# A change to a kernel

A Trainium2 kernel in raw Bass. Each change is traced through the code before it is run; then its result is given, and at the end why.

## The inputs

From the reference program:

~~~python
D_MODEL = 1024
BATCH = 1
SEQ = 256
DEPTH = 2
HEAD_DIM = 64
ATTN_SCALE = HEAD_DIM ** -0.5
ROPE_THETA = 10000.0
Q_BLOCK = 128
NEG_INF = -1e30
NORM_EPS = 1e-6
A_HEADS = D_MODEL // (4 * HEAD_DIM)
A_KV_HEADS = max(1, A_HEADS // 2)
A_WINDOW = 128
B_HEADS = D_MODEL // (4 * HEAD_DIM)
B_KV_HEADS = 1
CMP_STRIDE = 16
CMP_LEN = 2 * CMP_STRIDE
CMP_HIDDEN = 4 * HEAD_DIM
SLC_LEN = 64
SLC_TOPK = 16
NSA_WINDOW = 512
SLC_FORCED_SCORE = 1e9
C_HEAD_DIM = 128
C_HEADS = D_MODEL // (2 * C_HEAD_DIM)
CONV_WIDTH = 4
GDN_CHUNK = 64
D_FF_RAW = -(-8 * D_MODEL // 3)
D_FF = -(-D_FF_RAW // 256) * 256
A_Q = A_HEADS * HEAD_DIM
A_KV = A_KV_HEADS * HEAD_DIM
B_Q = B_HEADS * HEAD_DIM
B_KV = B_KV_HEADS * HEAD_DIM
B_GATES = 3 * B_HEADS
C_QK = C_HEADS * C_HEAD_DIM
MIX_WIDTH = A_Q + B_Q + C_QK
IN_SPLITS = (A_Q, A_KV, A_KV, B_Q, B_KV, B_KV, B_KV, B_KV, B_KV, B_KV, B_GATES, 3 * C_QK, C_QK, C_HEADS, C_HEADS)
IN_WIDTH = sum(IN_SPLITS)
N_HEADS = 16
A_HEADS_2 = 8
def setup_inputs(seed=0):
    out = dict(first_inputs(seed))
    for name, value in second_inputs(seed + 1).items():
        if name != "x":
            out[name + "_2"] = value
    return out
def setup_inputs(seed=0):
    import zlib
    import numpy as np
    out = dict(_drawn_inputs(seed))
    spreads = {}
    factors = {'attn_sinks': 5.828,
     'cmp_pe_k': 8.0,
     'cmp_pe_v': 3.861,
     'idx_k_norm_2': 3.211,
     'ffn_norm_2': 2.752,
     'conv_b_2': 2.769,
     'final_norm_2': 2.835}
    for name, (base, spread) in spreads.items():
        noise = np.random.default_rng([zlib.crc32(name.encode()), seed]).standard_normal(out[name].shape)
        drawn = base * np.exp(spread * noise) if base else spread * noise
        out[name] = jnp.asarray(drawn.astype(out[name].dtype))
    for name, factor in factors.items():
        out[name] = (out[name] * factor).astype(out[name].dtype)
    return out
~~~

## The kernel

This version passes the check below. Parts that the changes do not touch are left out, as marked.

~~~python
import concourse.bass as bass
from concourse import mybir
from contextlib import ExitStack
F32 = mybir.dt.float32
F32R = mybir.dt.float32r
ALU = mybir.AluOpType
ACT = mybir.ActivationFunctionType
AX = mybir.AxisListType
P = 128
S = 256
QT = S // P
D = 1024
KT = D // P
# ... lines 14 to 16 left out
DFF = 2816
FT = DFF // P
CH = 512
HALF = KT * CH // 2
AHEAD = 3
ADA_L = 6 * D // CH
ADA = L1 * ADA_L
ADA_FIRST = 2 * D // CH
SLOTS = 3
# ... lines 26 to 40 left out
BIAS_W = 384
# ... lines 42 to 46 left out
CN = dict(cos=(0, 256), sin=(256, 256), ident=(512, 128), rot=(640, 128), ones=(768, 128), halves=(896, 128),
# ... lines 48 to 50 left out
CNW = 2894
class Chain:
    def __init__(self, eng, sem):
        self.eng, self.sem, self.n = eng, sem, 0
    def mark(self, ins):
        self.n += 1
        ins.then_inc(self.sem, 1)
    def wait(self):
        self.eng.wait_ge(self.sem, self.n)
    def __call__(self, ins):
        self.mark(ins)
        self.wait()
def hybrid_then_mixture(nc, xT, c, vec1, vec2, consts, dist, table, ada, w_mix, w_tok, w_cmp, w_out, w_gu, w_dn,
                        even_in, even_tail, odd_in, w_o2, w_up2, w_dn2, y, bias_dram,
                        bias_wide):
    phases = {}
# ... lines 67 to 69 left out
    ada_at = []
    KINDS = dict(columns=((2, 4), (1, 2, 3, 4)), tokens=((1, 3), (2, 3)), rows=((1, 3), (2, 3)),
                 down=((1, 2), (2,)), tail=((1, 4), (2, 3, 4)), compress=((), ()))
    def phase(name, kinds, size=HALF, ada_after=()):
        ph = phases[name] = dict(n0=count["chunk"], e0=count["event"], t0=count["tile"], u0=len(halves), chunks=len(kinds),
                                 at=[], kinds=kinds, tile_event=[])
        for j, kind in enumerate(kinds):
            ends, tiles = KINDS[kind]
            e, n = count["event"], count["chunk"]
            ph["at"].append(n)
            halves.extend((n, part, size, e + end) for part, end in enumerate(ends))
            ph["tile_event"].extend(e + t for t in tiles)
            count["event"] += ends[-1] if ends else 1
            chunk_end.append(("event", count["event"]))
            count["chunk"] += 1
            if j in ada_after:
                ada_chunks(1)
        count["tile"] = ph["t0"] + len(ph["tile_event"])
        ph["u1"] = len(halves)
    def ada_chunks(n):
        for _ in range(n):
            ada_at.append(count["chunk"])
# ... lines 92 to 107 stand in the diff
    phase("up0", UP)
    phase("down0", DOWN, FT * P // 2)
    phase("odd", ["columns"] * 4 + ["tokens"] * 2)
    phase("o1", OUT)
    phase("up1", UP)
    phase("down1", DOWN, FT * P // 2)
    late = [u for l in range(L1) for u in range(phases[f"out{l}"]["u0"], phases[f"out{l}"]["u0"] + AHEAD)]
    norm_input = [None, "out0", "dn0", "out1", "dn1", None, "o0", "down0", "o1", "down1"]
    in_place = 4
    split_norms = [n for n in range(len(norm_input) - 1) if n != in_place]
    norm_end = [KT * (n + 1 - (n >= in_place)) for n in range(len(norm_input))]
    ctx = ExitStack()
    with ctx:
        def sb(name, shape):
            return ctx.enter_context(nc.sbuf_tensor(name, shape, F32))
        def sem(name):
            return ctx.enter_context(nc.semaphore(name))
        first_byte = (nc.sbuf_base + 31) // 32 * 32
        ring = sb("ring", [P, SLOTS, KT * CH])
# ... lines 127 to 130 left out
        sizes = dict(ring=4 * SLOTS * KT * CH, h=4 * KT * S, mix=4 * KT * S, lg=4 * DEPTH * NG * S)
        x = sb("x", [P, KT, S])
        v1 = sb("v1", [P, L1, V1W])
        v2 = sb("v2", [P, 2, V2W])
        cn = sb("cn", [P, CNW])
        c_in = sb("c_in", [P, KT])
        c_silu = sb("c_silu", [P, KT])
        table_sb = sb("table_sb", [33, 16])
# ... lines 139 to 160 left out
        h_lo = split_part("h_lo", "h", 0, KT, S)
        mix_lo = split_part("mix_lo", "mix", 0, KT, S)
        hi_T = split_part("hi_T", "lg", 0, KT, S)
        w_hi = split_part("w_hi", "arena", 6656, AHEAD, HALF)
        act_lo = split_part("act_lo", "arena", 0, FT, S)
        act_hi = split_part("act_hi", "arena", 12800, FT, S)
        def view(at, *shape):
            size = 1
            for n in shape:
                size *= n
            flat = arena[:, at:at + size]
            if len(shape) == 1:
                return flat
            if len(shape) == 2:
                return flat.rearrange("p (a b) -> p a b", a=shape[0])
            return flat.rearrange("p (a b c) -> p a b c", a=shape[0], b=shape[1])
# ... lines 177 to 185 left out
        act_T = view(0, FT, S)
        cv = view(FT * S, 2, 2, S)
# ... lines 188 to 207 left out
        dist_sb = view(21056, 2, BIAS_W)[0:33]
        tab_rows = view(21824, 2, BIAS_W)[0:16]
# ... lines 210 to 216 stand in the diff
        wi = view(6400, QT, 16)
        max8 = view(6432, 8)
# ... lines 219 to 224 stand in the diff
        def vec_b(l, name):
            at, n = V2[name]
            return v2[:, l, at:at + n]
        def const(name):
            at, n = CN[name]
            return cn[:, at:at + n]
        ident = const("ident")
        upper = const("upper")
        def over(ap, n):
            return ap.rearrange("p (a m) -> p a m", a=1).to_broadcast([ap.shape[0], n, ap.shape[1]])
# ... lines 235 to 240 stand in the diff
        gemm_freed = sem("gemm_freed")
        c_ready = sem("c_ready")
        x_ready = sem("x_ready")
        acc_ready = sem("acc_ready")
        mod_ready = sem("mod_ready")
        mod_read = sem("mod_read")
        sq_ready = sem("sq_ready")
        ssq_ready = sem("ssq_ready")
        std_ready = sem("std_ready")
# ... lines 250 to 257 left out
        h_ready = sem("h_ready")
# ... lines 259 to 317 left out
        dve_chain = sem("dve_chain")
# ... lines 319 to 388 left out
        def _(sp):
            sp.dma_start(c_in[:, :], c).then_inc(c_loaded, 16)
            def load(n, src, size):
                if n >= SLOTS:
                    kind, value = chunk_end[n - SLOTS]
                    sp.wait_ge(gemm_ready if kind == "event" else acc_ready, value)
                sp.dma_start(ring[:, n % SLOTS, 0:size], src).then_inc(slot_in[n % SLOTS], 16)
            def load_phase(name, src, per_chunk, size):
                ph = phases[name]
                n0, e0, chunks = ph["n0"], ph["e0"], ph["chunks"]
                turns = (chunks - SLOTS) // SLOTS if per_chunk else 0
                for j in range(min(SLOTS, chunks)):
                    load(n0 + j, src[j], size)
                if turns > 1:
                    with sp.Fori(0, turns) as i:
                        for j in range(SLOTS):
                            sp.wait_ge(gemm_ready, i * (SLOTS * per_chunk) + e0 + per_chunk * (j + 1))
                            sp.dma_start(ring[:, (n0 + j) % SLOTS, 0:size].rearrange("p (a n) -> p a n", a=1),
                                         src[bass.ds(i * SLOTS + SLOTS + j, 1)].rearrange("a p n -> p a n"))\
                                .then_inc(slot_in[(n0 + j) % SLOTS], 16)
                    done = SLOTS * (turns + 1)
                else:
                    done = min(SLOTS, chunks)
                for j in range(done, chunks):
                    load(n0 + j, src[j], size)
            full = KT * CH
            def load_ada(m):
# ... lines 416 to 428 stand in the diff
                    if j % 2 == 0:
# ... lines 430 to 449 stand in the diff
            sp.wait_ge(gemm_freed, phases["even"]["t0"])
            for a in range(2):
                skewed = bass.AP(tensor=bias_wide.tensor, offset=a * 16 * P * BIAS_W + P - 1,
                                 ap=[[BIAS_W - 1, P], [P * BIAS_W, 16], [1, S]])
                sp.dma_start(bias2[:, a, :, :], skewed).then_inc(bias_in, 16)
            for j in range(SLOTS, phases["even"]["chunks"]):
                load(phases["even"]["n0"] + j, even_in[j], full)
            load(phases["tail"]["n0"], even_tail, KT * TAILW)
            load_phase("o0", w_o2[0], 0, full)
            load_phase("up0", w_up2[0], 4, full)
            load_phase("down0", w_dn2[0], 2, FT * P)
            load_phase("odd", odd_in, 0, full)
            load_phase("o1", w_o2[1], 0, full)
            load_phase("up1", w_up2[1], 4, full)
            load_phase("down1", w_dn2[1], 2, FT * P)
            sp.wait_ge(h_ready, norm_end[-1])
            sp.dma_start(y, h[:, :, :]).then_inc(y_out, 16)
            sp.wait_ge(y_out, 16)
        @block.tensor
        def _(pe):
            def chunk_in(n):
                pe.wait_ge(slot_in[n % SLOTS], 16 * (n // SLOTS + 1))
# ... lines 472 to 479 left out
            def split_half(u, cols):
                n, part, size, _ = halves[u]
                hi = w_hi[:, u % AHEAD, 0:size].rearrange("p (k n) -> p k n", n=cols)
                lo = w_lo[:, n % SLOTS, part * size:(part + 1) * size].rearrange("p (k n) -> p k n", n=cols)
# ... lines 484 to 491 left out
            def channel_tile(out, w, col, src, k0=0, ks=KT, first=None):
                (wh, wl), (xh, xl) = w, src
                for k in range(ks):
                    if first is not None:
                        pe.wait_ge(h_ready, first + k + 1)
                    last = three(out, (wh[:, k, col:col + P], wl[:, k, col:col + P]), (xh[:, k0 + k, :], xl[:, k0 + k, :]),
                                 k0 + k == 0, k0 + k == KT - 1)
                return last
            def token_tile(out, w, lo, hi, src, qt, k0=0, ks=KT):
                (wh, wl), (xh, xl) = w, src
# ... lines 502 to 506 left out
            def columns_chunk(name, nn, j, src, first=None, after=None):
                for part in range(2):
                    u = phases[name]["u0"] + 2 * nn + part
                    half_in(u)
                    w = split_half(u, CH // 2)
                    for m in range(2):
                        t = j + 2 * part + m
                        tile_free(name, t)
                        channel_tile(bank[:, t % 4, 0:S], w, m * P, src, first=first if t == 0 else None)\
                            .then_inc(gemm_ready, 1)
                        if after:
                            after(t)
            def tokens_chunk(name, nn, j):
                for part in range(2):
                    u = phases[name]["u0"] + 2 * nn + part
                    half_in(u)
                    w = split_half(u, CH // 2)
                    for qt in range(QT):
                        if part == 0:
                            tile_free(name, j + qt)
                        last = token_tile(bank[:, (j + qt) % 4, CH // 2 * part:CH // 2 * (part + 1)], w, 0, CH // 2,
                                          (hi_T, h_lo), qt)
                        if part == 1 or qt == QT - 1:
                            last.then_inc(gemm_ready, 1)
            def norm_sums(n):
                for k in range(KT):
                    if k % 2 == 0:
                        pe.wait_ge(sq_ready, 4 * n + k // 2 + 1)
                    last = nc.tensor.matmul(bank[:, 7, 0:S], const("ones"), h[:, k, :],
                                            start=(k == 0), stop=(k == KT - 1))
                last.then_inc(ssq_ready, 1)
            def modulations(m0, m1):
                for m in range(m0, m1):
# ... lines 540 to 546 stand in the diff
                u0, u1 = stages[name]
                def scores(u):
# ... lines 549 to 578 left out
                for u in range(u0, u1):
                    if m_next and u in (u0 + 1, u0 + 2):
                        modulations(m_next + u - u0 - 1, m_next + u - u0)
# ... lines 582 to 585 left out
            def delta_net(l, m_next):
                g0 = 15 * l
                u_end = stages[f"hybrid{l}"][1]
                def group(j, srcs, done):
                    if j >= 4:
                        pe.wait_ge(gt_copied, done)
                    for i, src in enumerate(srcs):
                        last = nc.tensor.transpose(bank[:, j % 4, i * P:i * P + P], src, ident)
# ... lines 594 to 606 left out
                modulations(m_next, m_next + 1)
                pe.wait_ge(scaled, l + 1)
                lists = [[kb[:, 4 * cc + i, :] for i in range(4)] for cc in range(2)] \
                    + [[kn[:, 4 * cc + i, :] for i in range(4)] for cc in range(2)] \
# ... lines 611 to 622 stand in the diff
                        if lv:
                            pe.wait_ge(x_upd, l * 2 * LEVELS + 2 * (lv - 1) + half + 1)
# ... lines 625 to 666 left out
                    group(13 + cc, [o_n[:, GH * cc + i, :] for i in range(GH)], g0 + 13)
            def projection(name, done):
# ... lines 669 to 675 stand in the diff
                    for part in range(2):
                        pe.wait_ge(w_lo_ready, split + part)
# ... lines 678 to 684 stand in the diff
                    for j in range(SLOTS):
                        one(j, i * (2 * SLOTS) + u0 + 2 * j + 1, i * (4 * SLOTS) + t0 + 4 * j - 3)
                for j in range(SLOTS * turns, 11):
                    one(j, u0 + 2 * j + 1, t0 + 4 * j - 3)
# ... lines 689 to 696 stand in the diff
                            pe.wait_ge(hidden_ready, done - (5 if part == 0 else 0))
                        u = ph["u0"] + 2 * j + part
                        half_in(u)
                        wh, wl = split_half(u, P)
                        for k in range(FT // 2):
                            kk = FT // 2 * part + k
# ... lines 703 to 717 stand in the diff
                def rotate(j):
                    if 8 <= j < 14:
# ... lines 720 to 725 left out
                for nn in range(5):
                    if nn in (2, 4):
                        modulations(m + nn // 2 - 1, m + nn // 2)
                    columns_chunk(f"in{l}", nn, 4 * nn, (hi_T, h_lo), norm_end[n] - KT, rotate)
                tokens_chunk(f"in{l}", 5, 20)
                modulations(m + 2, m + 3)
                for qt in range(QT):
                    tile_free(f"tok{l}", qt)
                for part in range(2):
                    u = phases[f"tok{l}"]["u0"] + part
                    half_in(u)
                    for qt in range(QT):
                        last = token_tile(bank[:, (22 + qt) % 4, 0:TOKW], split_half(u, TOKW), 0, TOKW, (hi_T, h_lo), qt,
                                          KT // 2 * part, KT // 2)
                        if part == 1 or qt == QT - 1:
                            last.then_inc(gemm_ready, 1)
                pe.wait_ge(xpe_ready, 2 * (l + 1))
                for kv in range(2):
                    nn = phases[f"cmp{l}"]["n0"] + kv
                    chunk_in(nn)
                    w = ring[:, nn % SLOTS, :].rearrange("p (k n) -> p k n", k=CMP_PAIRS)
# ... lines 747 to 751 left out
                    last.then_inc(gemm_ready, 1)
# ... lines 753 to 763 left out
                pe.wait_ge(gemm_freed, phases[f"out{l}"]["t0"])
                attention(f"hybrid{l}", m + 3)
# ... lines 766 to 774 stand in the diff
            n += 1
            for l, name in enumerate(("even", "odd")):
                norm_sums(n)
                j = 0
                for nn, kind in enumerate(phases[name]["kinds"]):
# ... lines 780 to 782 left out
                    else:
                        columns_chunk(name, nn, j, (hi_T, h_lo), norm_end[n] - KT)
                        j += 4
                if l == 0:
                    tile_free("tail", 0)
                    for part in range(2):
# ... lines 789 to 791 left out
                        last = channel_tile(bank[:, 0, 0:S], w, 0, (hi_T, h_lo), KT // 2 * part, KT // 2)
                        if part == 1:
                            last.then_inc(gemm_ready, 1)
                        for qt in range(QT):
                            last = token_tile(bank[:, 1 + qt, 0:16], w, P, P + 16, (hi_T, h_lo), qt, KT // 2 * part, KT // 2)
                            if part == 1 or qt == QT - 1:
                                last.then_inc(gemm_ready, 1)
# ... lines 799 to 815 left out
                else:
                    pe.wait_ge(gemm_freed, phases["o1"]["t0"])
# ... lines 818 to 825 stand in the diff
        @block.scalar
        def _(act):
            ch = Chain(act, act_chain)
            def norm_squares(n):
                ph = phases[norm_input[n]] if norm_input[n] else None
                for j in range(4):
                    if ph:
                        each = (ph["u1"] - ph["u0"]) // 4
                        ahead = [ph["u0"] + each * j + i + AHEAD for i in range(each)]
                        for u in ahead if j < 3 else ahead[:-1]:
                            high(u)
                        act.wait_ge(gemm_freed, ph["t0"] + 2 * j + 2)
                    elif n:
                        act.wait_ge(x_ready, 2 * j + 2)
                    nc.scalar.activation(h[:, 2 * j:2 * j + 2, :], x[:, 2 * j:2 * j + 2, :], ACT.Square)\
                        .then_inc(sq_ready, 1)
                act.wait_ge(ssq_ready, n + 1)
                nc.scalar.activation(std[:, :], bank[:, 7, 0:S], ACT.Sqrt, bias=const("eps"), scale=1.0 / D)\
                    .then_inc(std_ready, 1)
                if ph:
                    high(ahead[-1])
            def norm_high(n, shift=None):
                for k in range(KT):
                    act.wait_ge(hn_ready, KT * split_norms.index(n) + k + 1)
                    if shift is None:
                        ins = nc.scalar.activation(hi_T[:, k, :], h[:, k, :], ACT.Copy)
                    else:
                        ins = nc.scalar.activation(hi_T[:, k, :], h[:, k, :], ACT.Identity, bias=shift[:, k:k + 1])
                    ins.then_inc(h_hi_ready, 1)
            def high(u, turn=None, late_now=False):
                if u >= len(halves) or (u in late and not late_now):
                    return
                n, part, size, _ = halves[u]
                slot, arrived = n % SLOTS, 16 * (n // SLOTS + 1)
                if part == 0:
                    act.wait_ge(slot_in[slot], arrived if turn is None else turn * 16 + arrived)
                if u >= AHEAD:
                    used = halves[u - AHEAD][3]
                    act.wait_ge(gemm_ready, used if turn is None else turn * (4 * SLOTS) + used)
                nc.scalar.activation(w_hi[:, u % AHEAD, 0:size], ring[:, slot, part * size:(part + 1) * size], ACT.Copy)\
# ... lines 866 to 869 left out
            def take(name, j, dst, src, func=ACT.Copy):
                act.wait_ge(gemm_ready, phases[name]["tile_event"][j])
                nc.scalar.activation(dst, src, func).then_inc(gemm_freed, 1)
# ... lines 873 to 896 left out
            def delta_net(l):
# ... lines 898 to 905 left out
                nc.scalar.activation(hi_T[:, 0:4, :], mix[:, 0:4, :], ACT.Copy).then_inc(mix_hi_ready, 1)
# ... lines 907 to 946 left out
                for cc in range(2):
# ... lines 948 to 950 left out
                    nc.scalar.activation(hi_T[:, 4:8, cs], ps, ACT.Copy).then_inc(mix_hi_ready, 1)
# ... lines 952 to 955 left out
            def hidden_high(j):
                at = slice(2 * j, 2 * j + 2) if isinstance(j, int) else bass.ds(j * 2, 2)
# ... lines 958 to 964 stand in the diff
            act.wait_ge(tab_copied, 2)
# ... lines 966 to 972 stand in the diff
                if l == 0:
                    for u in range(AHEAD):
# ... lines 975 to 994 left out
                act.wait_ge(gemm_ready, phases[f"cmp{l}"]["e0"] + 2)
# ... lines 996 to 1004 left out
                norm_squares(n + 1)
                norm_high(n + 1, mod[:, l, 24:32])
                ph = phases[f"gu{l}"]
                def gate_chunk(j, turn=None):
                    step = 0 if turn is None else turn * (4 * SLOTS)
                    chunk = j if turn is None else turn * SLOTS + j
                    for b in range(2):
                        act.wait_ge(gemm_ready, step + ph["e0"] + 4 * j + 2 * b + 1)
# ... lines 1013 to 1026 left out
            for l, name in enumerate(("even", "odd")):
# ... lines 1028 to 1077 left out
                def value_chunk(j, turn=None):
# ... lines 1079 to 1084 left out
                    for b in range(2):
                        act.wait_ge(gemm_ready, step + ph["e0"] + 4 * j + 2 * b + 2)
# ... lines 1087 to 1106 left out
        def _(dve):
            V = nc.vector
            ch = Chain(dve, dve_chain)
            def normalise(n, scale, out, sig):
                dve.wait_ge(std_ready, n + 1)
# ... lines 1112 to 1115 left out
            def norm_low(n, shift=None):
                for k in range(KT):
                    dve.wait_ge(h_hi_ready, KT * split_norms.index(n) + k + 1)
                    if shift is None:
                        ins = V.tensor_tensor(h_lo[:, k, :], h[:, k, :], hi_T[:, k, :].bitcast(F32), ALU.subtract)
                    else:
                        ins = V.scalar_tensor_tensor(out=h_lo[:, k, :], in0=h[:, k, :], scalar=shift[:, k:k + 1],
                                                     in1=hi_T[:, k, :].bitcast(F32), op0=ALU.add, op1=ALU.subtract)
                    ins.then_inc(h_ready, 1)
                if norm_input[n]:
                    low(phases[norm_input[n]]["u1"] - 1 + AHEAD)
            def low(u, turn=None, late_now=False):
                if u >= len(halves) or (u in late and not late_now):
                    return
                n, part, size, _ = halves[u]
# ... lines 1131 to 1189 left out
            def delta_net(l):
# ... lines 1191 to 1204 left out
                V.tensor_scalar(a, a, 1.0, None, ALU.add).then_inc(g_arg, 1)
# ... lines 1206 to 1229 left out
                ch.wait()
# ... lines 1231 to 1240 left out
                ch.mark(V.tensor_tensor(Dm, Dm, over(upper, NCH), ALU.mult))
                ch.mark(V.tensor_tensor(kbg, kb[:, GH:NCH], along(eg[:, GH:NCH], GD), ALU.mult))
                ch.mark(V.tensor_tensor(kd, kn[:, 0:GH], along(ekd[:, 0:GH], GD), ALU.mult))
                V.tensor_tensor(qd, qn[:, GH:NCH], along(eg[:, GH:NCH], GD), ALU.mult).then_inc(scaled, 1)
                ch.wait()
                for b in range(4):
                    dve.wait_ge(kq_ready, 4 * l + b + 1)
                    ps = bank[:, KQ_BANKS[b], :].rearrange("p (i a n) -> p i a n", i=2, a=2)
                    ch.mark(V.tensor_tensor(MT[:, 2 * b:2 * b + 2], ps[:, :, 0, :], Dm[:, 2 * b:2 * b + 2], ALU.mult))
                    ch.mark(V.tensor_tensor(QKT[:, 2 * b:2 * b + 2], ps[:, :, 1, :], Dm[:, 2 * b:2 * b + 2], ALU.mult))
                ch.wait()
# ... lines 1252 to 1273 left out
                V.tensor_reduce(out=small[:, 144:152], in_=sq_tok, op=ALU.add, axis=AX.X).then_inc(g_arg, 1)
                dve.wait_ge(g_fun, 5 * l + 5)
                ch(V.reciprocal(small[:, 152:160], small[:, 152:160]))
                for cc in range(2):
                    cs = slice(GH * cc, GH * cc + GH)
                    ps = bank[:, 4 + 2 * cc, :].rearrange("p (a n) -> p a n", a=4)
                    ch.mark(V.tensor_tensor(o_n[:, cs], ps, along(small[:, 152 + GH * cc:156 + GH * cc], GD), ALU.mult))
                ch.wait()
# ... lines 1282 to 1284 left out
                    mix_low(3 * l + cc + 2, slice(4, 8), slice(cc * P, cc * P + P))
            def residual(name, gate):
# ... lines 1287 to 1297 stand in the diff
                        dve.wait_ge(mod_read, 2)
                    dve.wait_ge(gemm_ready, ph["tile_event"][k])
                    ps = bank[:, k % 4, 0:S]
                    if gate is None:
                        ins = V.tensor_tensor(x[:, k, :], x[:, k, :], ps, ALU.add)
                    else:
                        ins = V.scalar_tensor_tensor(out=x[:, k, :], in0=ps, scalar=gate[:, k:k + 1], in1=x[:, k, :],
                                                     op0=ALU.mult, op1=ALU.add)
# ... lines 1306 to 1310 left out
            def weigh(m):
                at = ada_at[m]
                dve.wait_ge(slot_in[at % SLOTS], 16 * (at // SLOTS + 1))
# ... lines 1314 to 1320 stand in the diff
                                                 op0=ALU.mult, op1=ALU.add)
                    if k < KT - 1:
                        ch(ins)
                ins.then_inc(acc_ready, 1)
            def modulation(l, m0, m1):
                at = MOD_COL + 4 * ADA_L * l
                ch(V.tensor_tensor(mod[:, l, 4 * m0:4 * m1], bank[:, 7, at + 4 * m0:at + 4 * m1],
                                   vec(l, "ada_b")[:, 4 * m0:4 * m1], ALU.add))
            def norm_gain(l, part):
                return V.scalar_tensor_tensor(out=gain[:, l, part, :], in0=mod[:, l, 24 * part + 8:24 * part + 16],
                                              scalar=1.0, in1=vec(l, ("norm_mix", "norm_ffn")[part]),
                                              op0=ALU.add, op1=ALU.mult)
            V.memset(conv_in[:, :, 0:3], 0.0).then_inc(act_ready, 1)
            dve.wait_ge(act_ready, 1)
            dve.wait_ge(c_ready, 1)
            for m in range(ADA_FIRST):
                weigh(m)
            n = 0
            for l in range(L1):
# ... lines 1340 to 1346 stand in the diff
                    dve.wait_ge(mod_read, 1)
                normalise(n, gain[:, l, 0, :], h, hn_ready)
                norm_low(n, mod[:, l, 0:8])
                m = ADA_L * l + ADA_FIRST
                u0 = phases[f"in{l}"]["u0"]
# ... lines 1352 to 1366 stand in the diff
                    ch(V.tensor_tensor(tmp[:, 1, :], bank[:, 4 + t % 2, 0:S], const("sin"), ALU.mult))
                    V.tensor_tensor(rot[:, t, :], tmp[:, 0, :], tmp[:, 1, :], ALU.add).then_inc(rope_done, 1)
# ... lines 1369 to 1373 left out
                for kv, pe_name in enumerate(("pe_k", "pe_v")):
                    for two, rows in enumerate((LO, HI)):
                        base = raw[rows, 6 + kv, :].rearrange("p (n q a) -> p a q n", q=8, a=2)[:, two]
                        for hf in range(2):
                            last = V.tensor_tensor(
                                xpe[rows, kv, 8 * hf:8 * hf + 8, :], base[:, :, hf:hf + N_CMP],
                                along(vec(l, pe_name)[rows, 8 * hf:8 * hf + 8], N_CMP), ALU.add)
                    last.then_inc(xpe_ready, 1)
                cw = vec(l, "conv").rearrange("p (j t) -> p j t", j=4)
# ... lines 1383 to 1389 stand in the diff
                            ch.wait()
                        for t in range(4 * part, 4 * part + 4):
                            src, wt = conv_in[:, t, tap:tap + S], cw[:, tap, t:t + 1]
                            if tap == 0:
                                ins = V.tensor_scalar(conv[:, t, :], src, wt, None, ALU.mult)
                            else:
                                ins = V.scalar_tensor_tensor(out=conv[:, t, :], in0=src, scalar=wt, in1=conv[:, t, :],
                                                             op0=ALU.mult, op1=ALU.add)
                            if tap == 3 and t % 4 == 3:
                                ins.then_inc(conv_ready, 1)
                            else:
                                ch.mark(ins)
# ... lines 1402 to 1417 stand in the diff
                residual(f"out{l}", mod[:, l, 16:24])
                normalise(n + 1, gain[:, l, 1, :], h, hn_ready)
                norm_low(n + 1, mod[:, l, 24:32])
                ph = phases[f"gu{l}"]
                def gate_chunk(j, turn=None):
                    step = 0 if turn is None else turn * (4 * SLOTS)
                    tiles = 0 if turn is None else turn * (2 * SLOTS)
                    for b in range(2):
                        dve.wait_ge(sg_ready, tiles + FT * l + 2 * j + b + 1)
                        dve.wait_ge(gemm_ready, step + ph["e0"] + 4 * j + 2 * b + 2)
# ... lines 1428 to 1436 left out
                with dve.Fori(0, turns) as i:
                    for j in range(SLOTS):
# ... lines 1439 to 1446 stand in the diff
            low(phases["dn1"]["u1"] - 1 + AHEAD)
            n += 1
            for l, name in enumerate(("even", "odd")):
# ... lines 1450 to 1453 left out
                if l == 0:
# ... lines 1455 to 1459 left out
                    for i in range(QT * 4):
                        qt, g, w = i // 4, i % 4, P * (i // 4 + 1)
                        dve.wait_ge(ix_relu, i + 1)
                        for s in range(NG):
                            col = wi[:, qt, NG * g + s:NG * g + s + 1]
                            src = rel[:, i % 2, s, 0:w]
                            if g == 0 and s == 0:
                                ins = V.tensor_scalar(score[:, qt, 0:w], src, col, None, ALU.mult)
                            else:
                                ins = V.scalar_tensor_tensor(out=score[:, qt, 0:w], in0=src, scalar=col,
                                                             in1=score[:, qt, 0:w], op0=ALU.mult, op1=ALU.add)
# ... lines 1471 to 1475 left out
                        if g == 3:
                            mask = const("causal0") if qt == 0 else const("causal1")
                            ch(V.tensor_tensor(work[:, 0, 0:w], score[:, qt, 0:w], mask, ALU.add))
# ... lines 1479 to 1489 left out
                ph = phases[f"up{l}"]
                cw = vec_b(l, "conv_w").rearrange("p (j t) -> p j t", j=3)
                def value_chunk(j, turn=None):
                    step = 0 if turn is None else turn * (4 * SLOTS)
                    tiles = 0 if turn is None else turn * (2 * SLOTS)
                    for b in range(2):
                        dve.wait_ge(cv_ready, tiles + FT * l + 2 * j + b + 1)
                        for tap in (1, 0):
                            shift = 2 - tap
                            for half in range(2):
                                at = 4 * j + 2 * b + half
                                at = slice(at, at + 1) if turn is None else bass.ds(turn * (4 * SLOTS) + at, 1)
                                if tap == 0:
                                    dve.wait_ge(tap_done, step + 2 * FT * l + 4 * j + 2 * b + half + 1)
                                V.scalar_tensor_tensor(out=cv[:, b, half, shift:S], in0=bank[:, 2 * b + half, 0:S - shift],
                                                       scalar=cw[:, tap, at], in1=cv[:, b, half, shift:S],
                                                       op0=ALU.mult, op1=ALU.add)\
                                    .then_inc(tap_done if tap else gemm_freed, 1)
                        low(ph["u0"] + 2 * j + b + AHEAD, turn)
                    for b in range(2):
                        dve.wait_ge(sg_ready, tiles + FT * (L1 + l) + 2 * j + b + 1)
# ... lines 1511 to 1524 left out
            normalise(n, const("final2"), h, h_ready)
        @block.gpsimd
        def _(pool):
            ch = Chain(pool, pool_chain)
            G = nc.gpsimd
            def attention(name):
                u0, u1 = stages[name]
                for u in range(u0, u1):
                    U, b, w = units[u], u % DEPTH, units[u]["w"]
                    pool.wait_ge(rec_ready, u + 1)
                    out = lg[:, b, :, 0:w]
                    ins = G.tensor_tensor(out, out, along(rec[:, b, :], w), ALU.mult)
                    if U.get("valid") is not None:
# ... lines 1538 to 1551 stand in the diff
    import numpy as np
    f = np.float32
    i, j = np.arange(P)[:, None], np.arange(P)[None, :]
# ... lines 1555 to 1575 left out
    parts["eps"] = np.full((P, 1), EPS)
# ... lines 1577 to 1581 left out
    dist = np.zeros((33, 2, BIAS_W), f)
    seen = d >= 0
    for a in range(2):
        dist[bucket[seen], a, np.nonzero(seen)[0]] = 1.0
    dist[32, 0] = np.where(seen, 0.0, NEG)
    times = ((d <= 128) * 1 + (d % 4 == 0) + (d % 16 == 0)) * seen
    dist[32, 1] = np.where(times > 0, np.log(np.maximum(times, 1)), NEG)
    return parts, dist
def kernel(**inputs):
# ... lines 1591 to 1609 left out
    w_mix, w_tok, vec1 = [], [], []
    for l in range(L1):
        w = a["w_in"][l]
        aq, bq = w[:, 0:256].reshape(D, 4, HD), w[:, 512:768]
        first = np.concatenate([aq[:, 0], aq[:, 2], aq[:, 1], aq[:, 3], w[:, 256:384], bq, w[:, 896:960], w[:, 1024:1088],
# ... lines 1615 to 1625 left out
    vec2 = []
# ... lines 1627 to 1631 left out
    parts, dist = shape_constants()
    knorm = a["idx_k_norm_2"][0]
    parts.update(final1=cols(a["final_norm"]), final2=cols(a["final_norm_2"]),
                 knorm=np.concatenate([knorm, knorm])[:, None])
    consts = np.concatenate([np.asarray(parts[n], np.float32) for n in CN], axis=1)
    table = np.concatenate([a["rel_bias_2"].reshape(32, 4, 4)[:, :, slots].reshape(32, 16), np.ones((1, 16), np.float32)])
# ... lines 1638 to 1640 left out
    arrays = dict(
        xT=a["x"][0].T.reshape(KT, P, S).transpose(1, 0, 2), c=cols(a["c"][0]),
        vec1=np.stack(vec1, axis=1), vec2=np.stack(vec2, axis=1), consts=consts, dist=dist, table=table,
        ada=np.concatenate([chunks(a["ada_w"][l], CH) for l in range(L1)]), w_mix=np.stack(w_mix), w_tok=np.stack(w_tok),
        w_cmp=np.stack([np.stack([pack(a[n][l]) for n in ("cmp_k_w1", "cmp_v_w1")]) for l in range(L1)]),
        w_out=np.stack([halved(a["w_out"][l]) for l in range(L1)]),
# ... lines 1647 to 1662 left out
~~~

## The check

Each version is built for the chip and then run in the instruction-level simulator with its race detector on. The run must end, and the outputs must be finite and agree with the reference within bounds. A version can fail by a data race, a semaphore race, a deadlock, NaN or inf, wrong values, a read of memory that it has not written, or a refusal by the build. The simulator fills memory that was never written with NaN and refuses most reads of bytes that still belong to an earlier tile. The race detector takes semaphore waits and drains, with what follows from them, as order. Queue order serves between TensorE's matmuls and transposes, except in the row-tile case below; on another engine it does not order a compute instruction's write after an earlier compute instruction's read, whatever the distance. It also counts as data races, when nothing orders them, two engines on one PSUM bank and 32-partition quadrant, reads included; two matmuls from different row tiles of one tiling mode into one bank and quadrant; and two Pool instructions in which different Q7 cores both read or both write the same 16 partitions, the cores being counted from each operand's start partition. A wait on an engine's compute instruction covers its earlier compute instructions. Most reads of SBUF or PSUM bytes last written under another tensor's name are refused, padding included.

## Change 1, to the kernel above

~~~diff
--- before.py
+++ after.py
@@ -92,16 +92,17 @@
             count["ada"] += 1
             chunk_end.append(("sums", count["ada"]))
             count["chunk"] += 1
+    NEXT_ADA = (1, 4)
     UP, DOWN, OUT = ["columns"] * 11, ["down"] * 8, ["columns"] * 2
     ada_chunks(ADA_FIRST)
     for l in range(L1):
         phase(f"in{l}", ["columns"] * 5 + ["tokens"], ada_after=(0, 2, 4))
         phase(f"tok{l}", ["rows"], KT * TOKW // 2)
         phase(f"cmp{l}", ["compress"] * 2)
-        ada_chunks(3)
-        phase(f"out{l}", OUT, ada_after=(0, 1))
+        ada_chunks(7 if l == 0 else 5)
+        phase(f"out{l}", OUT)
         phase(f"gu{l}", UP)
-        phase(f"dn{l}", DOWN, FT * P // 2, ada_after=range(ADA_FIRST) if l == 0 else ())
+        phase(f"dn{l}", DOWN, FT * P // 2, ada_after=NEXT_ADA if l == 0 else ())
     phase("even", ["columns", "columns", "tokens"] * 2 + ["columns"] * 2)
     phase("tail", ["tail"], KT * TAILW // 2)
     phase("o0", OUT)
@@ -210,7 +211,8 @@
         rot = view(13312, 7, S)
         xpe = view(16384, 2, CMP_PAIRS * N_CMP).rearrange("p a (k n) -> p a k n", k=CMP_PAIRS)
         tmp = sg
-        acc = view(18432, 2, CH)
+        sums_early = view(18432, 2, CH)
+        sums_late = view(21056, 2, CH)
         qk2 = view(0, 25, S)
         vv2 = view(12800, QT, 1024)
         bias2 = view(14912, 2, 16, S)
@@ -219,6 +221,8 @@
         rel = mix[:, :, :].rearrange("p (a s) n -> p a s n", a=2)
         score, work, selm = h[:, 0:2, :], h[:, 2:4, :], h[:, 4:6, :]
         bank = ctx.enter_context(nc.psum_tensor("bank", [P, 8, 512], F32))
+        def acc(m):
+            return sums_early if m < ADA_FIRST or ADA_FIRST <= m % ADA_L < ADA_FIRST + 5 else sums_late
         def vec(l, name):
             at, n = V1[name]
             return v1[:, l, at:at + n]
@@ -235,6 +239,7 @@
         def along(ap, n):
             return ap.rearrange("p (m a) -> p m a", a=1).to_broadcast([ap.shape[0], ap.shape[1], n])
         consts_in = sem("consts_in")
+        tables_in = sem("tables_in")
         c_loaded = sem("c_loaded")
         slot_in = [sem(f"slot_in{s}") for s in range(SLOTS)]
         gemm_ready = sem("gemm_ready")
@@ -416,13 +421,12 @@
                 load(ada_at[m], ada[m], full)
             for l in range(L1):
                 if l == 0:
-                    for m in range(SLOTS):
+                    for dst, src in ((x[:, :, :], xT), (cn[:, :], consts), (v1[:, :, :], vec1)):
+                        sp.dma_start(dst, src).then_inc(consts_in, 16)
+                    for m in range(ADA_FIRST):
                         load_ada(m)
-                    for dst, src in ((cn[:, :], consts), (x[:, :, :], xT), (v1[:, :, :], vec1),
-                                     (v2[:, :, :], vec2), (dist_sb[:, :, :], dist), (table_sb[:, :], table)):
-                        sp.dma_start(dst, src).then_inc(consts_in, 16)
-                    for m in range(SLOTS, ADA_FIRST):
-                        load_ada(m)
+                    for dst, src in ((dist_sb[:, :, :], dist), (table_sb[:, :], table), (v2[:, :, :], vec2)):
+                        sp.dma_start(dst, src).then_inc(tables_in, 16)
                 m = ADA_L * l + ADA_FIRST
                 for j, at in enumerate(phases[f"in{l}"]["at"]):
                     load(at, w_mix[l][j], full)
@@ -430,20 +434,18 @@
                         load_ada(m + j // 2)
                 load(phases[f"tok{l}"]["n0"], w_tok[l], KT * TOKW)
                 load_phase(f"cmp{l}", w_cmp[l], 0, full)
-                for j in range(3, 6):
+                for j in range(3, 10 if l == 0 else 8):
                     load_ada(m + j)
-                for j, at in enumerate(phases[f"out{l}"]["at"]):
-                    load(at, w_out[l][j], full)
-                    load_ada(m + 6 + j)
                 if l == 0:
                     sp.wait_ge(tab_out, 16)
                     sp.dma_start(bias_wide, bass.AP(tensor=bias_dram.tensor, offset=0,
                                                     ap=[[BIAS_W, 32], [0, P], [1, BIAS_W]])).then_inc(wide_out, 16)
+                load_phase(f"out{l}", w_out[l], 0, full)
                 load_phase(f"gu{l}", w_gu[l], 4, full)
                 for j, at in enumerate(phases[f"dn{l}"]["at"]):
                     load(at, w_dn[l][j], FT * P)
-                    if l == 0 and j < ADA_FIRST:
-                        load_ada(ADA_L + j)
+                    if l == 0 and j in NEXT_ADA:
+                        load_ada(ADA_L + 2 + NEXT_ADA.index(j))
             for j in range(SLOTS):
                 load(phases["even"]["n0"] + j, even_in[j], full)
             sp.wait_ge(wide_out, 16)
@@ -540,7 +542,7 @@
                     pe.wait_ge(acc_ready, m + 1)
                     for t in range(4):
                         at = MOD_COL + 4 * m + t
-                        last = nc.tensor.matmul(bank[:, 7, at:at + 1], acc[:, m % 2, t * P:t * P + P],
+                        last = nc.tensor.matmul(bank[:, 7, at:at + 1], acc(m)[:, m % 2, t * P:t * P + P],
                                                 const("ones")[:, 0:1], start=True, stop=True)
                     last.then_inc(mod_ready, 1)
             def attention(name, m_next=None):
@@ -611,12 +613,14 @@
                     + [[qn[:, 4 * cc + i, :] for i in range(4)] for cc in range(2)] + [[qd[:, i, :] for i in range(4)]]
                 for j, srcs in enumerate(lists):
                     group(6 + j, srcs, g0 + 6 + j - 3)
+                modulations(m_next + 1, m_next + 2)
                 pe.wait_ge(gt_copied, g0 + 13)
                 for ch in range(NCH):
                     last = nc.tensor.matmul(bank[:, KQ_BANKS[ch // 2], (ch % 2) * S:(ch % 2) * S + S], knT[:, ch, :],
                                             kbqT[:, ch, :, :].rearrange("p a n -> p (a n)"), start=True, stop=True)
                     if ch % 2:
                         last.then_inc(kq_ready, 1)
+                modulations(m_next + 2, m_next + 3)
                 for lv in range(LEVELS):
                     pe.wait_ge(mb_ready, l * LEVELS + lv + 1)
                     for half in range(2):
@@ -669,7 +673,7 @@
                 pe.wait_ge(mix_ready, done)
                 for nn in range(2):
                     columns_chunk(name, nn, 4 * nn, (hi_T, mix_lo))
-            def up(name):
+            def up(name, first):
                 ph = phases[name]
                 u0, t0 = ph["u0"], ph["t0"]
                 def one(j, split, free):
@@ -678,7 +682,8 @@
                         w = split_half(u0 + 2 * j + part, CH // 2)
                         for m in range(2):
                             pe.wait_ge(gemm_freed, free + 2 * part + m)
-                            channel_tile(bank[:, 2 * part + m, 0:S], w, m * P, (hi_T, h_lo)).then_inc(gemm_ready, 1)
+                            channel_tile(bank[:, 2 * part + m, 0:S], w, m * P, (hi_T, h_lo),
+                                         first=first if (j, part, m) == (0, 0, 0) else None).then_inc(gemm_ready, 1)
                 turns = 11 // SLOTS
                 pe.wait_ge(gemm_freed, t0)
                 with pe.Fori(0, turns) as i:
@@ -689,8 +694,9 @@
             def down(name, done):
                 ph = phases[name]
                 for j in range(KT):
-                    if name == "dn0" and 1 <= j <= ADA_FIRST:
-                        modulations(ADA_L + j - 1, ADA_L + j)
+                    if name == "dn0" and j - 2 in NEXT_ADA:
+                        m = ADA_L + 2 + NEXT_ADA.index(j - 2)
+                        modulations(m, m + 1)
                     tile_free(name, j)
                     for part in range(2):
                         if j == 0:
@@ -703,15 +709,19 @@
                             last = three(bank[:, j % 4, 0:S], (wh[:, k, :], wl[:, k, :]),
                                          (act_hi[:, kk, :], act_lo[:, kk, :]), kk == 0, kk == FT - 1)
                         last.then_inc(gemm_ready, 1)
-            pe.wait_ge(consts_in, 16 * 6)
+            pe.wait_ge(consts_in, 16 * 3)
+            norm_sums(0)
+            pe.wait_ge(std_ready, 1)
             modulations(0, ADA_FIRST)
+            pe.wait_ge(tables_in, 16 * 3)
             for a in range(2):
                 last = nc.tensor.matmul(bank[0:16, a, 0:BIAS_W], table_sb[:, :], dist_sb[:, a, :], start=True, stop=True)
             last.then_inc(tab_ready, 1)
             n = 0
             for l in range(L1):
-                pe.wait_ge(mod_read, l + 1)
-                norm_sums(n)
+                if l:
+                    pe.wait_ge(mod_read, l + 1)
+                    norm_sums(n)
                 pe.wait_ge(tab_copied, 2)
                 ph = phases[f"in{l}"]
                 m = ADA_L * l + ADA_FIRST
@@ -766,9 +776,9 @@
                 delta_net(l, m + 5)
                 projection(f"out{l}", 3 * (l + 1))
                 norm_sums(n + 1)
-                pe.wait_ge(h_ready, norm_end[n + 1])
-                up(f"gu{l}")
-                modulations(m + 6, m + 8)
+                up(f"gu{l}", norm_end[n + 1] - KT)
+                if l == 0:
+                    modulations(ADA_L, ADA_L + 2)
                 down(f"dn{l}", 11 * (l + 1))
                 n += 2
             norm_sums(n)
@@ -818,8 +828,7 @@
                 attention(name)
                 projection(f"o{l}", 3 * L1 + 2 * (l + 1))
                 norm_sums(n + 1)
-                pe.wait_ge(h_ready, norm_end[n + 1])
-                up(f"up{l}")
+                up(f"up{l}", norm_end[n + 1] - KT)
                 down(f"down{l}", 11 * (L1 + l + 1))
                 n += 2
             norm_sums(n)
@@ -958,7 +967,8 @@
                 nc.scalar.activation(act_hi[:, at, :], act_T[:, at, :], ACT.Copy).then_inc(act_hi_ready, 1)
             act.wait_ge(c_loaded, 16)
             nc.scalar.activation(c_silu[:, :], c_in[:, :], ACT.Silu).then_inc(c_ready, 1)
-            act.wait_ge(consts_in, 16 * 6)
+            act.wait_ge(consts_in, 16 * 3)
+            norm_squares(0)
             act.wait_ge(tab_ready, 1)
             for a in range(2):
                 nc.scalar.activation(tab_rows[:, a, :], bank[0:16, a, 0:BIAS_W], ACT.Copy).then_inc(tab_copied, 1)
@@ -966,7 +976,8 @@
             act.dma_start(bias_dram.rearrange("a h d -> h a d"), tab_rows[:, :, :]).then_inc(tab_out, 16)
             n = 0
             for l in range(L1):
-                norm_squares(n)
+                if l:
+                    norm_squares(n)
                 if l == 0:
                     act.wait_ge(tab_out, 16)
                 u0, name = phases[f"in{l}"]["u0"], f"in{l}"
@@ -1287,11 +1298,7 @@
                 ph = phases[name]
                 each = 2 if ph["kinds"][0] == "down" else 1
                 for k in range(KT):
-                    if name == "dn0" and k < ADA_FIRST:
-                        weigh(ADA_L + k)
-                    if name.startswith("out") and k in (2, 4):
-                        weigh(ADA_L * int(name[3:]) + ADA_FIRST + 5 + k // 2)
-                    if name == "dn0" and k == ADA_FIRST + 1:
+                    if name == "dn0" and k == KT - 1:
                         dve.wait_ge(mod_ready, ADA_L + ADA_FIRST)
                         modulation(1, 0, ADA_FIRST)
                         norm_gain(1, 0).then_inc(mod_read, 1)
@@ -1314,7 +1321,7 @@
                 if m >= 2:
                     dve.wait_ge(mod_ready, m - 1)
                 w = ring[:, at % SLOTS, :].rearrange("p (k n) -> p k n", k=KT)
-                out = acc[:, m % 2, :]
+                out = acc(m)[:, m % 2, :]
                 ch(V.tensor_scalar(out, w[:, 0, :], c_silu[:, 0:1], None, ALU.mult))
                 for k in range(1, KT):
                     ins = V.scalar_tensor_tensor(out=out, in0=w[:, k, :], scalar=c_silu[:, k:k + 1], in1=out,
@@ -1340,7 +1347,7 @@
                 if l:
                     ch(V.memset(conv_in[:, :, 0:3], 0.0))
                 if l == 0:
-                    dve.wait_ge(consts_in, 16 * 6)
+                    dve.wait_ge(consts_in, 16 * 3)
                     dve.wait_ge(mod_ready, ADA_FIRST)
                     modulation(0, 0, ADA_FIRST)
                     norm_gain(0, 0).then_inc(mod_read, 1)
@@ -1352,15 +1359,12 @@
                 if l == 0:
                     for u in range(AHEAD):
                         low(u)
-                weigh(m)
                 for i in range(3):
                     low(u0 + i + AHEAD)
                 t0 = phases[f"in{l}"]["t0"]
                 for t in range(6):
                     if t % 2 == 0:
                         low(u0 + 3 + t // 2 + AHEAD)
-                    if t == 2:
-                        weigh(m + 1)
                     dve.wait_ge(gemm_freed, t0 + t + 1)
                     dve.wait_ge(rot_ready, 6 * l + t + 1)
                     ch.mark(V.tensor_tensor(tmp[:, 0, :], raw[:, t, :], const("cos"), ALU.mult))
@@ -1383,7 +1387,6 @@
                 for part in range(3):
                     if part == 2:
                         low(u0 + 9 + AHEAD)
-                        weigh(m + 2)
                     dve.wait_ge(gemm_freed, t0 + 8 + 4 * part + 4)
                     for tap in range(4):
                         if tap:
@@ -1402,16 +1405,13 @@
                     if part < 2:
                         low(u0 + 7 + part + AHEAD)
                 low(u0 + 10 + AHEAD)
-                weigh(m + 3)
                 dve.wait_ge(gate_exp, l + 1)
                 ch(V.tensor_scalar(small[:, 0:32], small[:, 0:32], 1.0, None, ALU.add))
                 ch(V.reciprocal(small[:, 0:32], small[:, 0:32]))
-                weigh(m + 4)
                 attention(f"hybrid{l}")
-                weigh(m + 5)
                 delta_net(l)
-                dve.wait_ge(mod_ready, m + 6)
-                modulation(l, ADA_FIRST, ADA_L - 2)
+                dve.wait_ge(mod_ready, m + 8)
+                modulation(l, ADA_FIRST, ADA_L)
                 ch(norm_gain(l, 1))
                 for u in range(AHEAD):
                     low(phases[f"out{l}"]["u0"] + u, late_now=True)
@@ -1439,8 +1439,6 @@
                         gate_chunk(j, i)
                 for j in range(SLOTS * turns, 11):
                     gate_chunk(j)
-                dve.wait_ge(mod_ready, m + 8)
-                modulation(l, ADA_L - 2, ADA_L)
                 residual(f"dn{l}", mod[:, l, 40:48])
                 n += 2
             normalise(n, const("final1"), x, x_ready)
@@ -1538,14 +1536,36 @@
                         ch(ins)
                         ins = G.tensor_tensor(out, out, U["valid"], ALU.mult)
                     ins.then_inc(probs_ready, 1)
+            def weigh(m):
+                at = ada_at[m]
+                pool.wait_ge(slot_in[at % SLOTS], 16 * (at // SLOTS + 1))
+                flat = ring[:, at % SLOTS, :]
+                w = flat.rearrange("p (k n) -> p k n", k=KT)
+                for k in range(KT):
+                    ch.mark(G.tensor_scalar(w[:, k, :], w[:, k, :], c_silu[:, k:k + 1], None, ALU.mult))
+                ch.wait()
+                size = KT * CH // 2
+                while size > CH:
+                    ch(G.tensor_tensor(flat[:, 0:size], flat[:, 0:size], flat[:, size:2 * size], ALU.add))
+                    size //= 2
+                pool.wait_ge(mod_ready, max(m - 1, ADA_FIRST))
+                G.tensor_tensor(acc(m)[:, m % 2, :], flat[:, 0:CH], flat[:, CH:2 * CH], ALU.add).then_inc(acc_ready, 1)
+            pool.wait_ge(c_ready, 1)
             for l in range(L1):
+                m = ADA_L * l + ADA_FIRST
+                for j in range(5):
+                    weigh(m + j)
                 attention(f"hybrid{l}")
+                for j in range(5, 8):
+                    weigh(m + j)
                 pool.wait_ge(mt_ready, l + 1)
                 for lv in range(LEVELS):
                     if lv >= 2:
                         pool.wait_ge(x_upd, l * 2 * LEVELS + 2 * (lv - 1))
                     lm = const("levels")[:, lv * P:lv * P + P]
                     G.tensor_tensor(MbT[:, lv % 2], MT, over(lm, NCH), ALU.mult).then_inc(mb_ready, 1)
+                for j in range(8, 8 + (ADA_FIRST if l == 0 else 0)):
+                    weigh(m + j)
             for name in ("even", "odd"):
                 attention(name)
 def shape_constants():
~~~

### Trace

1. Hunks, in order.
- Chunk plan: `NEXT_ADA = (1, 4)`; 7 (l=0) or 5 ada chunks after `cmp`, none after `out`, two inside `dn0`.
- `acc` splits into `sums_early` (arena 18432) and `sums_late` (21056, 1024 words), with the selector `acc(m)`.
- New semaphore `tables_in`.
- SP: x, cn and v1 on `consts_in` (48); dist, table and v2 on `tables_in` (48); ada loads follow the new plan; the `bias_wide` DMA goes ahead of the `out` loads.
- PE: `modulations` reads `acc(m)`; two more calls in `delta_net`; `up(name, first)` gets a per-k `h_ready` wait in place of the whole wait; the `dn0` modulations move; `norm_sums(0)` moves to the start with a `std_ready` wait.
- ACT: `norm_squares(0)` moves ahead of the `tab_ready` wait.
- DVE: every `weigh` for m ≥ 4 is removed; `modulation(1, 0, 4)` moves to k=7; `modulation(l, 4, 12)` waits `mod_ready` m+8.
- Pool: a new `weigh` scales the ring slot in place, folds it, writes `acc(m)` and increments `acc_ready`.

2. Constants. ADA_L = 6·1024/512 = 12 and ADA_FIRST = 4. With L1 = 2 there are 24 ada chunks. The plan gives 4 + 3 + 7 + 2 = 16 for l=0 and 3 + 5 = 8 for l=1, so 24. SP loads m = 0..3, 4..6, 7..13 (`range(3, 10)`), 14, 15, then 16..18 and 19..23. Pool weighs 4..8, 9..11, 12..15, then 16..20 and 21..23. PE modulates 0..3, 4, 5, 6, then 7 and 8 in `attention`, 9, 10, 11 in `delta_net`, 12 and 13 after `up`, 14 at j=3 and 15 at j=6 of `dn0`. All three sequences are ascending and complete.

3. Can increments from two engines meet one `acc_ready` wait? DVE gives 1..4 and Pool gives 5 onward. Pool's incrementing instruction follows `pool.wait_ge(mod_ready, max(m - 1, ADA_FIRST))`. For m=4 that is 4, reached only after PE passed `acc_ready` 4. The same wait, at m−1, shows that `modulations(m-2)` has read the half `m % 2` before it is overwritten. `consts_in` and `tables_in` are waited only at the full 48.

4. Who owns `sums_late`'s bytes? They are 21056..22080, over `dist_sb` (21056..21824) and the start of `tab_rows` (21824). `acc(m)` picks them for m = 9..15 and 21..23. The first write is `weigh(9)`, after `mod_ready` 8. `modulations(7)` follows PE's table matmuls and the `in0` chunks, whose weights come from ACT after `act.wait_ge(tab_out, 16)`. The readers of `dist_sb` and `tab_rows` are therefore done. Other arena views at lines 177 to 207 are left out.

5. Start-up cycle? ACT squares x after `consts_in` 48, PE sums into bank 7, ACT takes the Sqrt and increments `std_ready`. PE waits `std_ready` 1 before `modulations(0, 4)` writes bank 7 again. DVE's four weighs need `mod_ready` 1 and 2, which PE supplies in turn. The table loads come after `load_ada(3)`, which waits `acc_ready` 1, given by `weigh(0)` with no PE help. DVE's `modulation(0, 0, 4)` reads bank 7 after `mod_ready` 4, later than ACT's read. `pe.wait_ge(mod_read, 1)` is gone for l=0. The next PE write to bank 7, `modulations(4, 5)`, follows `in0` tiles that wait `h_ready`, which DVE increments after its chained modulation read. No cycle and no collision here.

6. Ring slots, l=0. Chunks are ada0..3 = 0..3; in0 = 4, 6, 7, 9, 10, 12 with ada4, 5, 6 = 5, 8, 11; tok 13; cmp 14, 15; ada7..13 = 16..22; out0 = 23, 24; gu0 from 25. Loading 23 needs chunk 20 (ada11) done, 24 needs ada12, 25 needs ada13. `weigh(12)` waits `mod_ready` 11 and `weigh(13)` waits 12, both given inside `delta_net`. Pool runs them after its level loop, which needs `mt_ready` and `x_upd` only. `weigh(11)` waits `mod_ready` 10, given at the first modulation of `delta_net`, before `mt_ready` is needed. In `dn0`, `weigh(14)` needs `mod_ready` 13, given before `down` starts. These all resolve.

7. Operands of Pool's `weigh`: `tensor_scalar` and `tensor_tensor` on SBUF, fp32, all from partition 0 over 128 partitions; sizes fold 2048, 1024, then 512 into `acc`. Dependent steps are chained by `ch`. The Trainium skill, "GPSIMD Engine Reference", says core k serves partitions 16k..16k+15, so each core stays on its own rows. One doubt remains: `w_lo` is indexed by slot like `ring`, its definition is left out, and `weigh` reads a slot only after `slot_in` shows the ada DMA has rewritten all 4096 words.

8. `up(name, first)`. The removed block is `pe.wait_ge(h_ready, norm_end[n + 1])`. Its replacement is `first=first if (j, part, m) == (0, 0, 0) else None`. In the `pe.Fori` body, `one(j, ...)` has a Python `j` in `range(SLOTS)`, so the test holds at j=0 and `channel_tile` waits `h_ready` at first+1 .. first+8 before each k. For `gu0`, n+1 = 1, `norm_end` = 16, first = 8, waits 9..16, the eight increments of `norm_low(1)`. On turns 1 and 2 the same values are already passed. Later tiles follow the k=7 wait. `hi_T[k]` is covered through DVE's `h_hi_ready` wait. The tail calls have j = 9, 10. Reads are ordered.

9. Bank 7 late in l=0. DVE's `modulation(0, 4, 12)` waits `mod_ready` 12, exactly `modulations(11)`. The next PE write, `norm_sums(1)`, follows `out0`, whose low halves DVE makes after that read. `modulations(12, 14)` come after `up`, and DVE reads columns for m=12..15 at k=7 after `mod_ready` 16; `norm_sums(2)` waits `mod_read` 2. Do the columns survive? `norm_sums` writes 0:256 and its start clears written-bits, not data, per the Trainium skill, "PSUM — Partial Sum Buffer"; `MOD_COL` is left out.

10. The two new modulations inside `delta_net`. Does another engine touch bank 7 then? `modulations(m_next + 2, ...)` sits after the `KQ_BANKS` matmuls, while DVE reads `bank[:, KQ_BANKS[b], :]` after `kq_ready`, with no wait between them. Each KQ bank is written over all 512 columns. Modulation columns 4.. wait in bank 7 until after `delta_net`, and in the passing code columns 4..9 already survive that stretch, so bank 7 cannot be a KQ bank. `group` uses banks 0..3 and the output uses 4 and 6. The lines 625 to 666 are left out, but a full-width use of bank 7 there would destroy the same columns.

11. Weighing. Counts agree on SP, PE, Pool and DVE; the shared `acc_ready` is ordered; no cycle was found. The riskiest new access is Pool's write to `sums_late` over `dist_sb` and `tab_rows`, closed by `pool.wait_ge(mod_ready, max(m - 1, ADA_FIRST))` for the printed views. `sums_late` now lives through `delta_net`, `gu0` and `dn0`; `act_hi` from 12800 at FT·S words ends by 18432 and stays clear. Residual risk lies with unprinted arena views and with the builder's treatment of in-place Pool writes to `ring`. The printed lines forecast a pass.

Verdict before the run: it passes the check (chance of passing: 57 in 100).

### Result

The version passed the check.

## Why change 1 passed

A near version failed with a data race:

~~~text
PsumBankConflict: PSUM bank conflict (core 0): PE WRITE(bank) and the earlier DVE READ(bank) both use PSUM bank 7, partitions 0-31, and nothing orders them: the earlier instruction is DVE instruction #388 and engine PE is only synchronized with DVE instructions through #386.
Prior Instruction I-13256 : DVE TensorTensor wait:S[mod_ready]>=16 out=[dt.float32@mod_set+48:[[96, 128], [1, 16]]] in=[dt.float32@bank_set+3888:[[4096, 128], [1, 16]], dt.float32@v1_set+684:[[1336, 128], [1, 16]]] op=AluOpType.add  update:S[dve_chain]++1
[cut]
~~~

From that version to this one:

~~~diff
--- before.py
+++ after.py
@@ -721,5 +721,5 @@
             for l in range(L1):
                 if l:
-                    pe.wait_ge(mod_read, l)
+                    pe.wait_ge(mod_read, l + 1)
                     norm_sums(n)
                 pe.wait_ge(tab_copied, 2)
~~~

The weakest place is PSUM bank 7 at the start of layer 1. The change moves `modulation(1, 0, ADA_FIRST)` to `k == KT - 1` of `residual("dn0")`. There VectorE reads bank 7 after `dve.wait_ge(mod_ready, ADA_L + ADA_FIRST)`, which is 16. TensorE's next write there in the printed code is `norm_sums(n)` with n = 2.

`mod_read` reaches 1 at `norm_gain(0, 0)` and 2 at `norm_gain(1, 0)`, which follows the chained read `ch(V.tensor_tensor(mod[...], bank[:, 7, ...], ...))`. So `pe.wait_ge(mod_read, l + 1)` at l = 1 waits for 2 and orders the write after that read.

The near version waits `mod_read` at `l`, which is 1 and was met in layer 0. Its message names I-13256: wait `mod_ready>=16`, out `mod_set+48`, 16 columns from `bank_set+3888`, in bank 7 (3584 to 4095). The part of the message shown does not name the TensorE instruction. The early matmuls of `norm_sums(2)` then wait only on `sq_ready`, which follows `gemm_freed` of earlier `dn0` tiles; this does not reach #388.

The columns read, 304 to 319 of the bank (3888 − 3584 = 304), are disjoint from the `0:S` that `norm_sums` writes. The rule comes from the check and from the Trainium skill, "PSUM — Partial Sum Buffer": two engines on one bank and quadrant collide even at different columns. Chip: not run.

The trace in hindsight. The forecast was right. Step 9 decided it: "`norm_sums(2)` waits `mod_read` 2" is the line the near version lacks. It was noted in one clause, while step 11 ranked the `sums_late` write as riskiest. Step 8's "The tail calls have j = 9, 10" holds on a recount: `turns` = 11 // 3 = 3, so the tail is `range(9, 11)`. Steps 4, 7, 9 and 10 rested on left-out lines (arena views, `w_lo`, `MOD_COL`, `KQ_BANKS`). The simulator pass settles those doubts and the in-place Pool writes to `ring` for the check only.

To carry over. When a VectorE read of a shared PSUM bank is moved later, find the next TensorE write to that bank, even at other columns, and recount that its wait value is the increment that follows the moved read, not one already met in an earlier layer.
